# A change to a kernel

A Trainium2 kernel in raw Bass. Each change is traced through the code before it is run; then its result is given, and at the end why.

## The inputs

From the reference program:

~~~python
D_MODEL = 1024
BATCH = 1
SEQ = 256
DEPTH = 2
HEAD_DIM = 64
NSA_HEADS = 8
NSA_KV_HEADS = 2
NSA_GROUP = NSA_HEADS // NSA_KV_HEADS
MOBA_HEADS = 8
MIX_WIDTH = (NSA_HEADS + MOBA_HEADS) * HEAD_DIM
ROT_DIM = HEAD_DIM // 4
ROPE_THETA = 500000.0
CMP_LEN = 32
CMP_STRIDE = 16
CMP_HIDDEN = 256
SLC_BLOCK = 64
SLC_TOPN = 16
WINDOW = 512
MOBA_BLOCK = 256
MOBA_TOPK = 3
Q_BLOCK = 128
SLC_CHUNK = 128
MOBA_CHUNK = 32
D_FF = 2816
EPS = 1e-6
NEG = -1e30
FORCE_BONUS = 1e4
NSA_Q_COLS = NSA_HEADS * HEAD_DIM
NSA_KV_COLS = 3 * 2 * NSA_KV_HEADS * HEAD_DIM
NSA_GATE_COLS = NSA_HEADS * 3
MOBA_COLS = 3 * MOBA_HEADS * HEAD_DIM
IN_COLS = NSA_Q_COLS + NSA_KV_COLS + NSA_GATE_COLS + MOBA_COLS
RW_HEADS = 8
RW_HEAD_DIM = 64
RW_WIDTH = RW_HEADS * RW_HEAD_DIM
RW_DECAY_RANK = 64
RW_ICLR_RANK = 64
RW_GATE_RANK = 128
RW_COLS = 3 * RW_WIDTH + RW_DECAY_RANK + RW_ICLR_RANK + RW_GATE_RANK
RW_GN_EPS = 64e-5
RET_HEADS = 4
RET_QK_DIM = 64
RET_V_DIM = 128
RET_CHUNK = 128
def setup_inputs(seed=0):
    out = dict(first_inputs(seed))
    for name, value in second_inputs(seed + 1).items():
        if name != "x":
            out[name + "_2"] = value
    return out
def setup_inputs(seed=0):
    import zlib
    import numpy as np
    out = dict(_drawn_inputs(seed))
    spreads = {}
    factors = {'norm_ffn1': 3.579,
     'norm_mix': 4.318,
     'pos_ck': 8.0,
     'norm_ffn2': 4.128,
     'rw_w_up_2': 8.0,
     'rw_a0_2': 6.018,
     'rw_k_k_2': 4.867,
     'rw_k_a_2': 4.236,
     'rw_lnx_g_2': 5.402,
     'rw_lnx_b_2': 8.0,
     'sg_ln_g_2': 6.443,
     'sg_ln_b_2': 23.897,
     'ffn_conv_b_2': 4.942,
     'sg_b_2': 3.03}
    for name, (base, spread) in spreads.items():
        noise = np.random.default_rng([zlib.crc32(name.encode()), seed]).standard_normal(out[name].shape)
        drawn = base * np.exp(spread * noise) if base else spread * noise
        out[name] = __import__('jax').numpy.asarray(drawn.astype(out[name].dtype))
    for name, factor in factors.items():
        out[name] = (out[name] * factor).astype(out[name].dtype)
    return out
~~~

## The kernel

This version passes the check below. Parts that the changes do not touch are left out, as marked.

~~~python
from collections import Counter
from contextlib import ExitStack
import concourse.bass as bass
import numpy as np
from concourse import mybir
F32 = mybir.dt.float32
ALU = mybir.AluOpType
ACT = mybir.ActivationFunctionType
AX = mybir.AxisListType.X
P = 128
D = 1024
KT = D // P
S = 256
# ... lines 14 to 59 left out
    at, place = 0, {}
# ... lines 61 to 78 left out
def norm_scalar(act, c, ph, t, before=None):
# ... lines 80 to 134 left out
NORM_COUNTS = dict(sumsq_ready=4, sum_ready=2, root_ready=2, rstd_ready=2, h_ready=4, turned=4, hT_high=4, hT_ready=4)
# ... lines 136 to 151 left out
class FfnMemory:
    def __init__(self, at, name, place):
        part = KT * FF_W
        def block(kind, col):
            return at(f"{name}_{kind}_{col}", col, [P, part], F32R if "split" in kind else F32)[:]
        self.hT = at(f"{name}_hT_split", place["hT"], [P, 2, KT, S], F32R)
        self.act = at(f"{name}_act_split", place["act"], [P, 2, 2, 2, S], F32R)
        self.arrived = [[block(f"arrived_gate_up{slot}", col) for col in cols] for slot, cols in enumerate(place["arrived"])]
        self.arrived_down = block("arrived_down", place["arrived_down"])
        self.parts = [[[block(f"split_gate_up{slot}", col) for col in cols] for cols in place["parts"][slot]] for slot in range(2)]
        self.down_parts = [[block("split_down", col) for col in cols] for cols in place["down_parts"]]
        if "taps" in place:
            self.taps = at(f"{name}_taps", place["taps"], [P, 2, CONV_W])
def blocks(first, *shape):
    width = KT * FF_W
    if not shape:
        return first
    step = width * int(np.prod(shape[1:]))
    return [blocks(first + n * step, *shape[1:]) for n in range(shape[0])]
def ffn_phase(nc, c, phase, mem, gain, weights, factor=0.5, conv=None, turn_banks=FIRST_BANKS, same_as=None):
# ... lines 172 to 176 left out
    hT_parts, act_parts = mem.hT, mem.act
# ... lines 178 to 180 left out
    w = [[split(mem.parts if part < 2 else mem.down_parts, part, slot) for slot in range(2)] for part in range(3)]
    hT = (hT_parts[:, 0], hT_parts[:, 1])
    act_high, act_low = act_parts[:, 0], act_parts[:, 1]
    acts = c.work[:, 0:4 * S].rearrange("p (s f n) -> p s f n", s=2, f=2)
    if conv is not None:
        conv_buf = c.h[:].rearrange("p t (a b n) -> p t a b n", a=2, b=2)
        taps = mem.taps
# ... lines 188 to 193 left out
    def tap(slot, which, f, j):
        at = (which * 2 + f) * 4 + j
        return taps[:, slot, at:at + 1]
    def arrived(part, slot):
        return mem.arrived_down if part == 2 else mem.arrived[slot][part]
    def flat(a):
        return a.rearrange("p k n -> p (k n)")
    def sync(sp):
        def load_gu(i, slot, reuse):
            if reuse:
                sp.wait_ge(s["gu_split"], n0["gu_split"] + i * 2 - 2)
            for part in range(2):
                sp.dma_start(arrived(part, slot), weights[bass.ds(i * (3 * P) + part * P, P), :]
                             ).then_inc(s[gu_loaded[part][slot]], 16)
        def load_down(i, slot, reuse):
            if reuse:
                sp.wait_ge(s["down_split"], n0["down_split"] + i)
            sp.dma_start(arrived(2, slot), weights[bass.ds(i * (3 * P) + 2 * P, P), :]).then_inc(s["down"], 16)
        def load_taps(i, slot, reuse):
            if conv is not None:
                if reuse:
                    sp.wait_ge(s["act_ready"], n0["act_ready"] + i * 2 - 2)
                sp.dma_start(taps[:, slot], conv[bass.ds(i * P, P), :]).then_inc(taps_loaded[slot], 16)
# ... lines 217 to 241 left out
    def scalar(act):
        def high_part(i, slot, n_loads, reuse, part):
# ... lines 244 to 246 left out
            act.activation(flat(w[part][slot][0]), arrived(part, slot), ACT.Copy).then_inc(s["gu_high"], 1)
# ... lines 248 to 250 left out
        def high_down(i, slot, reuse):
# ... lines 252 to 254 left out
            act.activation(flat(w[2][slot][0]), arrived(2, slot), ACT.Copy).then_inc(s["down_high"], 1)
# ... lines 256 to 289 left out
        turned_high_scalar(act, c, turn_banks, ph, hT[0])
# ... lines 291 to 309 left out
    def low_part(dve, i, slot, part):
        dve.wait_ge(s["gu_high"], n0["gu_high"] + (i * 2 + part + (1 if ph.prev else 0)))
        high, low = w[part][slot]
        dve.tensor_tensor(flat(low), arrived(part, slot), plain(flat(high)), ALU.subtract).then_inc(s["gu_split"], 1)
# ... lines 314 to 318 left out
    def vector(dve):
# ... lines 320 to 322 left out
        def low_down(i, slot):
            dve.wait_ge(s["down_high"], n0["down_high"] + i + 1)
            high, low = w[2][slot]
            dve.tensor_tensor(flat(low), arrived(2, slot), plain(flat(high)), ALU.subtract).then_inc(s["down_split"], 1)
# ... lines 327 to 357 left out
        def first_gate(f, low_done):
            cols = slice(f * P, (f + 1) * P)
            value = arrived(0, 0).rearrange("p (k n) -> p k n", k=KT)[:, :, cols]
# ... lines 361 to 364 left out
        if ph.prev:
            turned_low_vector(dve, c, turn_banks, ph, hT[0], hT[1])
        else:
# ... lines 368 to 371 left out
            turned_low_vector(dve, c, turn_banks, ph, hT[0], hT[1])
# ... lines 373 to 399 left out
    def tensor(pe):
# ... lines 401 to 403 left out
        def hidden(i, slot, first=False):
            for f in range(2):
                bank = c.ps[2 * slot + f]
                for part in range(2):
# ... lines 408 to 414 left out
                    for k in range(KT):
                        if first and f == 0 and part == 0 and k in (0, KT // 2):
                            pe.wait_ge(s["hT_ready"], n0["hT_ready"] + (3 if k == 0 else 4))
                        last = matmul3(pe, bank[:, part * S:(part + 1) * S],
                                       (high[:, k, f * P:(f + 1) * P], low[:, k, f * P:(f + 1) * P]),
                                       (hT[0][:, k, :], hT[1][:, k, :]), k == 0, k == KT - 1)
# ... lines 421 to 475 left out
    def count_first():
        ph.counts.update(dict(gu_high=2 * N_CHUNK) if ph.prev else dict(gu_high=2 * N_CHUNK - 1, first_high=2, first_low=1))
# ... lines 478 to 483 left out
UNIT = KT * 2 * P
class Ring:
    def __init__(self, ph, used, use_counts, arrived, parts):
        self.arrived, self.parts = arrived, parts
        self.s, self.n0, self.used, self.use_counts = ph.s, ph.n0, used, use_counts
    def load(self, sp, n, src):
# ... lines 490 to 492 left out
        sp.dma_start(self.arrived[n % RING][:, 0:width], src).then_inc(self.s[f"unit{n % RING}"], 16)
    def high(self, eng, n, width=UNIT, part=None):
# ... lines 495 to 498 left out
        eng.activation(self.parts[n % RING][0][:, cols], self.arrived[n % RING][:, cols], ACT.Copy
                       ).then_inc(self.s["unit_high"], 4 if part is None else 1)
    def low(self, eng, n, width=UNIT, part=None):
# ... lines 502 to 504 left out
        last = eng.tensor_tensor(self.parts[slot][1][:, cols], self.arrived[slot][:, cols],
                                 plain(self.parts[slot][0][:, cols]), ALU.subtract)
        if part in (None, 3):
            last.then_inc(self.s["unit_split"], 1)
    def operand(self, n, first, width):
        return tuple(self.parts[n % RING][lo][:, first:first + width] for lo in range(2))
RING_NAMES = " unit0 unit1 unit2 unit_high unit_split"
def both(parts, *index):
    return tuple(parts[(slice(None), lo, *index)] for lo in range(2))
# ... lines 514 to 518 left out
def first_map(nc, c):
    def at(name, col, shape, dtype=F32):
        return nc.alloc_sbuf_tensor_at(name, shape, dtype, offset=FIRST_BASE + 4 * col)
    c.ffn = FfnMemory(at, "ffn", dict(hT=32, act=4128, arrived_down=6176, arrived=(blocks(9200, 2), blocks(23152, 2)),
                                      parts=(blocks(13296, 2, 2), blocks(27248, 2, 2)), down_parts=blocks(35440, 2, 2)))
# ... lines 524 to 535 left out
    widths = (UNIT, UNIT, W_UNIT)
    c.units_arrived = [at(f"mixer_arrived{n}", col, [P, w]) for n, (col, w) in enumerate(zip((23152, 25200, 43632), widths))]
    c.units_parts = [[at(f"mixer_parts{n}_{lo}", col + lo * w, [P, w], F32R)[:] for lo in range(2)] for n, (col, w) in enumerate(zip((27248, 31344, 35440), widths))]
# ... lines 539 to 572 left out
NSA_COUNTS = dict(gain_loaded=16, unit0=96, unit1=80, unit2=80, pos_loaded=32, wc1_loaded=32, wc2_loaded=64,
# ... lines 574 to 579 left out
def nsa_phase(nc, c, gain, w_in, pos, w_c1, w_c2, w_out, same_as=None):
# ... lines 581 to 595 left out
    last_job = [max(i for i, job in enumerate(jobs) if job[0] == u) for u in range(N_IN)]
    ring = Ring(ph, "projected", [last + 1 for last in last_job] + [N_JOBS + 1], c.units_arrived, c.units_parts)
    rotated_jobs = [i for i, j in enumerate(jobs) if j[2] == "rotate"]
    at = 0
# ... lines 600 to 614 left out
    parts = [c.branch_rows[:, b] for b in range(3)]
# ... lines 616 to 651 left out
    PIECE_AT = {u: p for p, u in enumerate(u for u in range(MOBA) if u % 4 != 3)}
# ... lines 653 to 663 left out
        prev, before = ph.prev.s, ph.prev.n0
        ph.prev.free_gain(sp)
        load_gain(sp, c, gain, s["gain_loaded"])
        at = 0
# ... lines 668 to 687 left out
    def scalar(act):
# ... lines 689 to 704 left out
        def exponent(u):
            keys = (units[u][0] + 1) * P
            col = column(*units[u])
# ... lines 708 to 710 left out
            act.activation(probs[u % (LAG + 1)][:, 0:keys], scores[u % 3][:, 0:keys], ACT.Exp, scale=-1.0,
                           bias=low[:, col:col + 1], accum_out=total[:, col:col + 1]).then_inc(s["exp_ready"], 1)
# ... lines 713 to 755 left out
    def vector(dve):
# ... lines 757 to 818 left out
        def compressed_sums():
# ... lines 820 to 824 left out
            for t in range(NT):
                col = column(t, 0, 0)
                last = dve.tensor_reduce(total[:, col:col + NH], cp4[:, t], AX, ALU.add)
# ... lines 828 to 848 left out
        def read_branch(t, b):
            if b == 0:
                dve.wait_ge(s["cmp_summed"], n0["cmp_summed"] + t + 1)
            dve.tensor_tensor(parts[b].rearrange("p (h d) -> p h d", d=DH),
# ... lines 853 to 855 left out
        def sum_branches(t):
            dve.wait_ge(s["branch_read"], n0["branch_read"] + BRANCH_ORDER.index((t, 2)) + 1)
            step(dve.tensor_tensor(parts[0], parts[0], parts[1], ALU.add))
            dve.tensor_tensor(o[:, t, 0:Q_COLS], parts[0], parts[2], ALU.add).then_inc(s["nsa_done"], 1)
# ... lines 860 to 866 left out
        def mask(u):
            t, b, h = units[u]
            keys = (t + 1) * P
            col = column(t, b, h)
# ... lines 871 to 873 left out
            dve.tensor_tensor_reduce(scores[u % 3][:, 0:keys], score_place(u), c.causal[:, S - keys:S],
                                     -SCALE, 3e38, ALU.add, ALU.min, low[:, col:col + 1]).then_inc(s["masked"], 1)
# ... lines 876 to 936 left out
    def tensor(pe):
# ... lines 938 to 951 left out
        def turned_job(i, ks):
            unit, col, _, _ = jobs[i]
            n_cols = WI_UNITS[unit][1]
            for k in ks:
                if i == 0 and k == KT // 2:
                    pe.wait_ge(s["hT_ready"], n0["hT_ready"] + 4)
                last = matmul3(pe, job_bank(i)[:, 0:S], ring.operand(unit, k * n_cols + col, P), both(c.hT_parts, k),
# ... lines 959 to 1157 left out
        self.of = {key: self.sb[:, at:at + n] for key, (at, n) in place.items()}
# ... lines 1159 to 1210 left out
def first_block(nc, c, c2, a, start, tables2, out):
# ... lines 1212 to 1217 left out
        before.nxt, ph.prev = ph, before
# ... lines 1219 to 1238 left out
    def rw_project(l):
        return rw_project_phase(nc, c2, a["norm1_g_2"][l], a["w_in_2"][l], a["vectors"][l], a["rw_w_up_2"][l],
                                a["rw_a_up_2"][l], a["rw_g_up_2"][l], halves[l], a["mix_w"][l],
                                (c2.first_arrived, c2.units_arrived)[l], (c2.first_parts, c2.units_parts)[l],
# ... lines 1243 to 1318 left out
        sp.dma_start(rows, gain.unsqueeze(0).to_broadcast([P, D])).then_inc(s["gain_loaded"], 16)
    def vector_norm(dve, t):
        inverse_root(dve, c, ph, t)
        if t == 0:
            dve.wait_ge(s["gain_loaded"], 16)
        for half in range(2):
            cols = slice(half * D // 2, (half + 1) * D // 2)
            dve.scalar_tensor_tensor(c.x[:, t, cols], c.x[:, t, cols], c.stat[:, 4 + t:5 + t], rows[:, cols],
                                     ALU.mult, ALU.mult).then_inc(s["residual_done"], 1)
    ph.load, ph.vector_norm = load, vector_norm
    return ph
RW_W, RW_GATE = 512, 128
HALF = RW_W // NT
RW_T = 14
PAIRS = 4
RW_COLS = RW_T * P
RET_H, RET_V = 4, 128
RET_OFF = RW_COLS
SG_OFF = RET_OFF + 2 * RET_H * DH + 2 * RET_H * RET_V
SG_W = 512
GATE_OFF = SG_OFF + 2 * SG_W
BR_W, N_BRANCH = 512, 3
DECAY = float(np.exp(-0.5))
LEVELS = 7
UNITS = 2 * NH
MIX_COLS = KT * P + 4 * P
PROJECT_COLS = [512, 768, 1536, 0, 256, 1024, 1280] + list(range(RET_OFF, GATE_OFF, 2 * P))
CONV_W = 16
def second_constants():
    c = {}
    half = DH // 2
    inv = (1.0 / (np.float32(10000.0) ** np.linspace(0.0, 1.0, half, dtype=np.float32))).astype(np.float32)
    ang = np.arange(S, dtype=np.float32)[:, None] * inv[None, :]
    cos, sin, swap = np.ones((P, S), np.float32), np.zeros((P, S), np.float32), np.zeros((P, P), np.float32)
    for base in (0, DH):
        for i in range(half):
            for d, src, sign in ((base + i, base + i + half, -1), (base + i + half, base + i, 1)):
                cos[d], sin[d] = np.cos(ang[:, i]), sign * np.sin(ang[:, i])
                swap[src, d] = 1
    c["ret_swap"], c["ret_cos"], c["ret_sin"] = swap, cos, sin
    gamma = 1.0 - 2.0 ** (-5.0 - np.arange(RET_H))
    j, i = np.arange(P)[:, None], np.arange(S)[None, :]
    for h in range(RET_H):
        first = np.where(i >= j, gamma[h] ** np.maximum(i - j, 0), 0)
        c[f"ret_decay{h}"] = np.concatenate([first, first[:, :P]], 1).astype(np.float32)
    s, t = np.arange(P)[:, None], np.arange(P)[None, :]
    before, until = (s < t).astype(np.float32), (s <= t).astype(np.float32)
    c["rw_mask"] = np.concatenate([before, until, before, until], 1)
    c["rw_mask_t"] = np.ascontiguousarray(before.T)
    for level in range(LEVELS):
        b = 2**level
        low = ((s // (2 * b) == t // (2 * b)) & (s % (2 * b) >= b) & (t % (2 * b) < b)).astype(np.float32)
        c[f"level{level}"] = low
    c["level0_t"] = np.ascontiguousarray(c["level0"].T)
    c["same_head"] = (s // DH == t // DH).astype(np.float32)
    c["head_pair"] = (s // DH == np.arange(2)[None, :]).astype(np.float32)
    c["rw_eps"] = np.full((P, 1), 64e-5, np.float32)
    c["ones"] = np.ones((P, P), np.float32)
    return c
SECOND_BASE = 58112
def second_map(nc, c):
    def at(name, col, shape, dtype=F32):
        return nc.alloc_sbuf_tensor_at(name, shape, dtype, offset=SECOND_BASE + 4 * col)
    c.hT_parts = at("normed_T_parts", 0, [P, 2, KT, S], F32R)
    c.vecs = at("vectors", 4096, [P, 40])
    c.mu, c.w0, c.a0, c.k_k, c.k_a, c.r_k = (c.vecs[:, a:b] for a, b in
                                             ((0, 14), (14, 18), (18, 22), (22, 26), (26, 30), (30, 34)))
    c.low_rank = at("low_rank", 4136, [P, 2 * RW_W])
    c.vt = at("rw_v_tokens", 5160, [P, NT, RW_W])
    c.ret_rot = at("ret_rot", 6184, [P, 4, S])
    c.ret_v = at("ret_v", 7208, [P, NT, RET_H * RET_V])
    c.ret_g = at("ret_g", 8232, [P, NT, RET_H * RET_V])
    c.st = at("row_stats", 9256, [P, 64])
    kept = at("rw_kept", 9320, [P, 4, PAIRS * S])
    c.gt = at("rw_g_tokens", 13416, [P, NT, RW_W])
    c.bonus = at("rw_bonus", 14440, [P, NT, NH])
    c.rw_small = at("rw_small", 14456, [P, 3, PAIRS, NT])
    LOCAL = 14480
    local = at("rw_local", LOCAL, [P, 8, PAIRS * S])
    c.rw = [local[:, n] for n in range(6)] + [kept[:, n] for n in range(4)] + [local[:, n] for n in (6, 7)]
# ... lines 1399 to 1408 stand in the diff
    c.z_t = at("inverse_T", LOCAL + 6144, [P, UNITS, P])[:]
    c.inner = at("inner", LOCAL + 8192, [P, 2, 512])
    c.rhs0 = at("rw_rhs", LOCAL + 9216, [P, RW_W])
    c.z = at("inverse", 37584, [P, UNITS, P])[:]
# ... lines 1413 to 1425 stand in the diff
    def __init__(self, c, s, layer):
        self.arrived, self.parts, self.s, self.layer = c.half_arrived, c.half_parts, s, layer
    def loads_of(self, n):
        in_layer = len(range(n % RING, N_HALF_UNITS, RING))
        return 16 * (self.layer * in_layer + n // RING + 1)
    def split_of(self, n):
        return self.layer * N_HALF_UNITS + n + 1
    def used_of(self, n):
        return self.layer * (N_HALF_UNITS - RING) + n + 1
    def load(self, sp, n, src):
        if n >= RING:
            sp.wait_ge(self.s["half_split"], self.split_of(n - RING))
        sp.dma_start(self.arrived[n % RING], src).then_inc(self.s[f"half{n % RING}"], 16)
    def high(self, act, n):
        act.wait_ge(self.s[f"half{n % RING}"], self.loads_of(n))
        if n >= RING:
            act.wait_ge(self.s["used"], self.used_of(n - RING))
        act.activation(self.parts[n % RING][:, 0], self.arrived[n % RING], ACT.Copy).then_inc(self.s["half_high"], 1)
    def low(self, dve, n):
        dve.wait_ge(self.s["half_high"], self.split_of(n))
        high, low = both(self.parts[n % RING])
        dve.tensor_tensor(low, self.arrived[n % RING], plain(high), ALU.subtract).then_inc(self.s["half_split"], 1)
    def operand(self, n, first, width):
        return tuple(self.parts[n % RING][:, lo, first:first + width] for lo in range(2))
def rw_project_phase(nc, c, gain, w_in, vecs, w_up, a_up, g_up, halves, mix_w, arrived, parts, half_after):
    ph = Phase(nc, "rw_project", "gain_loaded vecs_loaded low_loaded "
                               "projected copied keep_ready mixed "
                               "thin_ready small_ready z_ready act_step kk_ready heads_summed norm_ready "
                               "swapped rotated v_turned v_copied rk_ready bonus_ready g_ready "
                               "dve_step centred exps_ready" + NORM_NAMES + RING_NAMES)
    s = ph.s
    jobs = [(n // 2, n % 2 * P, "rw", to) for n, to in enumerate(
        [(K_, j) for j in range(4)] + [("thin", j) for j in range(2)] + [(which, j) for which in (R_, V_) for j in range(4)])]
    jobs += [(7 + j // 2, j % 2 * P, "ret", j) for j in range(4)]
    jobs += [(9 + n, 0, kind, n % 2) for n, kind in enumerate("ret_v ret_v ret_g ret_g sg_u sg_u sg_v sg_v".split())]
    N_UNITS = len(PROJECT_COLS)
    last_job = [max(i for i, job in enumerate(jobs) if job[0] == u) for u in range(N_UNITS)]
    ring = Ring(ph, "projected", [last + 1 for last in last_job], arrived, parts)
    mu_of = {K_: 4, R_: 0, V_: 8, "thin": 12}
    N_RW = 14
    rw = c.rw
    rw3 = [a.rearrange("p (j n) -> p j n", j=PAIRS) for a in rw]
    rw4 = [a.rearrange("p (j c n) -> p j c n", j=PAIRS, c=NT) for a in rw]
    kr = c.kr.rearrange("p j c (x n) -> p j c x n", x=2)
    sg = c.h[:].rearrange("p t (x n) -> p t x n", x=2)
    own = c.st[:, 0:N_RW]
    def mixed_place(to):
        which, j = to
        return c.thin[:, j, :] if which == "thin" else rw3[which][:, j]
    def mix_column(to):
        m = mu_of[to[0]] + to[1]
        return slice(m, m + 1)
    def sync(sp):
        prev, before = ph.prev.s, ph.prev.n0
        ph.prev.free_gain(sp)
        load_gain(sp, c, gain, s["gain_loaded"])
        sp.wait_ge(prev["hidden_ready"], before["hidden_ready"] + 2 * N_CHUNK - 2)
        for n in range(N_UNITS):
            ring.load(sp, n, w_in[n * P:(n + 1) * P, :])
            if n == 1:
                sp.wait_ge(prev["down_split"], before["down_split"] + N_CHUNK)
                sp.wait_ge(prev["act_ready"], before["act_ready"] + 2 * N_CHUNK)
                sp.dma_start(c.vecs[:, 0:34], vecs).then_inc(s["vecs_loaded"], 16)
                if ph.final:
                    ph.final.load(sp)
                    ph.tables.load(sp)
                sp.wait_ge(prev["bank_done"], before["bank_done"] + 2 * NT)
            if n == 2:
                sp.dma_start(c.low_rank[0:DH, 0:RW_W], w_up).then_inc(s["low_loaded"], 16)
                sp.dma_start(c.low_rank[DH:P, 0:RW_W], a_up).then_inc(s["low_loaded"], 16)
                sp.dma_start(c.low_rank[:, RW_W:], g_up).then_inc(s["low_loaded"], 16)
        for n, unit in enumerate(half_after):
            sp.wait_ge(s["unit_split"], unit + 1)
            halves.load(sp, n, mix_w[n * P:(n + 1) * P, :])
    def scalar(act):
        act.wait_ge(ph.prev.s["gu_split"], ph.prev.n0["gu_split"] + 2 * N_CHUNK)
        n_early = 1
        for n in range(n_early):
            ring.high(act, n)
        root_table(act, c)
# ... lines 1506 to 1669 left out
    def tensor(pe):
        turn_tensor(pe, c, FIRST_BANKS, ph)
        pe.wait_ge(s["hT_ready"], 3)
        def project(lo, hi, after=None):
            for i in range(lo, hi):
                unit, col, kind, to = jobs[i]
# ... lines 1676 to 1681 left out
                if kind in ("rw", "ret"):
                    for k in range(KT):
                        if i == 0 and k == KT // 2:
                            pe.wait_ge(s["hT_ready"], 4)
                        last = matmul3(pe, bank[:, 0:S], ring.operand(unit, k * S + col, P), both(c.hT_parts, k),
# ... lines 1687 to 1759 left out
HALF_UNIT = D
# ... lines 1761 to 1771 left out
def scan_mix_phase(nc, c, lnx_g, lnx_b, sg_ln_g, sg_ln_b, sg_w, sg_b, ring, mix_w):
# ... lines 1773 to 1809 left out
    place = {piece: m for m, piece in enumerate(PIECES)}
# ... lines 1811 to 1825 left out
    def sync(sp):
        sp.dma_start(ws, sg_w.rearrange("g i j -> i g j")).then_inc(s["ws_loaded"], 16)
        for i, v in enumerate((sg_ln_g, sg_ln_b)):
# ... lines 1829 to 1831 left out
        for n in range(RING, N_HALF_UNITS):
            ring.load(sp, n, mix_w[n * P:(n + 1) * P, :])
            if n == 8:
                sp.wait_ge(s["sg_done"], NT)
                for i, v in enumerate((lnx_g, lnx_b)):
# ... lines 1837 to 2161 left out
    def tensor(pe):
# ... lines 2163 to 2315 left out
        for i, which in enumerate((BH, KH)):
# ... lines 2317 to 2439 left out
def second_block(nc, c, a, out, halves, rw_project):
    for l in range(DEPTH):
# ... lines 2442 to 2444 left out
        conv_ffn = ffn_phase(nc, c, "conv_ffn", c.conv_ffn, a["norm2_g_2"][l], a["conv_ffn"][l], 1.0, a["conv"][l])
        last = l + 1 == DEPTH
        project = final_norm_phase(nc, c, "final", a["final_g_2"], out) if last else rw_project(l + 1)
        scan_mix.nxt, conv_ffn.prev = conv_ffn, scan_mix
        conv_ffn.nxt, project.prev = project, conv_ffn
        with nc.Block() as block:
            @block.sync
            def _(sp):
                scan_mix.sync(sp)
                conv_ffn.sync(sp)
# ... lines 2455 to 2459 left out
            def _(act):
                scan_mix.scalar(act)
                conv_ffn.scalar(act)
                project.scalar(act)
            @block.vector
            def _(dve):
                scan_mix.vector(dve)
                conv_ffn.vector(dve)
# ... lines 2468 to 2470 left out
            def _(pe):
                scan_mix.tensor(pe)
                conv_ffn.tensor(pe)
                if not last:
                    project.tensor(pe)
        end_phases(nc, scan_mix, conv_ffn, project)
# ... lines 2477 to 2483 left out
def laid_out(a):
# ... lines 2485 to 2490 left out
    a["w_in"] = np.concatenate([by_partition(w_in[:, :, col:col + n]) for col, n in WI_UNITS], 2)
# ... lines 2492 to 2507 left out
    a["mix_w"] = np.concatenate([half.reshape(DEPTH, P, HALF_UNIT) for half in halves], 1)
    a["w_in_2"] = np.concatenate([by_partition(a["w_in_2"][:, :, col:col + 2 * P]) for col in PROJECT_COLS], 1)
# ... lines 2510 to 2514 left out
    a["conv_ffn"] = chunked(up[:, :, :D_FF], up[:, :, D_FF:], a.pop("ffn_w_down_2"))
# ... lines 2516 to 2528 left out
~~~

## The check

Each version is built for the chip and then run in the instruction-level simulator with its race detector on. The run must end, and the outputs must be finite and agree with the reference within bounds. A version can fail by a data race, a semaphore race, a deadlock, NaN or inf, wrong values, a read of memory that it has not written, or a refusal by the build. The simulator fills memory that was never written with NaN and refuses most reads of bytes that still belong to an earlier tile. The race detector takes semaphore waits and drains, with what follows from them, as order. Queue order serves between TensorE's matmuls and transposes, except in the row-tile case below; on another engine it does not order a compute instruction's write after an earlier compute instruction's read, whatever the distance. It also counts as data races, when nothing orders them, two engines on one PSUM bank and 32-partition quadrant, reads included; two matmuls from different row tiles of one tiling mode into one bank and quadrant; and two Pool instructions in which different Q7 cores both read or both write the same 16 partitions, the cores being counted from each operand's start partition. A wait on an engine's compute instruction covers its earlier compute instructions. Most reads of SBUF or PSUM bytes last written under another tensor's name are refused, padding included.

## Change 1, to the kernel above

~~~diff
--- before.py
+++ after.py
@@ -1399,10 +1399,10 @@
     c.kr = kept[:, 2:4].rearrange("p a n -> p (a n)").rearrange("p (j c n) -> p j c n", j=PAIRS, c=NT)
     c.ret_raw = at("ret_raw", LOCAL + 8192, [P, 4, S])
     c.thin = at("thin", LOCAL + 9224, [P, 2, S])
-    c.units_arrived = [at(f"rw_project_arrived{n}", col, [P, UNIT])[:] for n, col in enumerate((36560, 38608, 40656))]
+    c.units_arrived = [at(f"rw_project_arrived{n}", col, [P, UNIT])[:] for n, col in enumerate((36656, 38704, 40752))]
     c.units_parts = [[at(f"rw_project_parts{n}_{lo}", col, [P, UNIT], F32R)[:] for lo, col in enumerate(cols)]
                      for n, cols in enumerate(((24272, 26320), (28368, 34512), (30416, 32464)))]
-    c.first_arrived = [at(f"first_project_arrived{n}", col, [P, UNIT])[:] for n, col in enumerate((28368, 40656, 36560))]
+    c.first_arrived = [at(f"first_project_arrived{n}", col, [P, UNIT])[:] for n, col in enumerate((28368, 40752, 36560))]
     c.first_parts = [[at(f"first_project_parts{n}_{lo}", col, [P, UNIT], F32R)[:] for lo, col in enumerate(cols)]
                      for n, cols in enumerate(((24272, 26320), (38608, 34512), (30416, 32464)))]
     c.pairs_of = at("pairs", LOCAL, [P, UNITS, 3 * P])[:]
@@ -1413,13 +1413,13 @@
     c.low = at("level_rows", 39632, [P, 2, 512])
     c.a_rows = at("a_rows", 34512, [P, UNITS, P])[:]
     c.y_parts = at("branches_T", 26320, [P, 2, 2, 4, S], F32R)
-    c.half_arrived = [at(f"mix_arrived{n}", col, [P, HALF_UNIT])[:] for n, col in enumerate((40656, 41680, 36560))]
+    c.half_arrived = [at(f"mix_arrived{n}", col, [P, HALF_UNIT])[:] for n, col in enumerate((40752, 41776, 36560))]
     c.half_parts = [at(f"mix_parts{n}", col, [P, 2, HALF_UNIT], F32R) for n, col in enumerate((30416, 32464, 24272))]
     c.y_rw_parts = at("rw_T_parts", 7208, [P, 2, 4, S], F32R)
     c.merged_parts = at("merged_parts", LOCAL, [P, 2, KT, S], F32R)
-    c.conv_ffn = FfnMemory(at, "conv_ffn", dict(hT=18560, act=40656, arrived=(blocks(8272, 2), blocks(26320, 2)), arrived_down=12368,
-                                                parts=(blocks(80, 2, 2), ((36560, 38608), (24272, 34512))),
-                                                down_parts=((14464, 16512), (30416, 32464)), taps=22672))
+    c.conv_ffn = FfnMemory(at, "conv_ffn", dict(hT=18656, act=30432, arrived=(blocks(8240, 2), blocks(26320, 2)), arrived_down=12368,
+                                                parts=(blocks(48, 2, 2), ((36656, 38704), (24240, 40752))),
+                                                down_parts=((14512, 16560), (32560, 34608)), taps=22752))
 R_, K_, V_, A_, LW, KK, BH, KH, KR, KR2, E1, E2 = range(12)
 class HalfUnits:
     NAMES = "half0 half1 half2 half_high half_split used"
~~~

### Trace

1. Hunk one: `units_arrived` moves by +96 columns, from (36560, 38608, 40656) to (36656, 38704, 40752), and `first_arrived[1]` moves from 40656 to 40752. Hunk two: `half_arrived` 0 and 1 move to 40752 and 41776. In `conv_ffn`, hT moves 18560→18656, act 40656→30432, arrived slot 0 8272→8240, parts slot 0 80→48, parts slot 1 to ((36656, 38704), (24240, 40752)), down_parts to ((14512, 16560), (32560, 34608)) and taps to 22752. No semaphore or PSUM bank changes.

2. Space. The highest end is 40752+2048 = 42800 columns, so 58112 + 4·42800 = 229312 bytes. 224 KiB is 229376, leaving 64 bytes. The Trainium skill's SBUF page gives 224 KiB active on trn2; the old end, 228928, was already past 208 KiB, so the scratch is not taken from this top. It fits.

3. Does conv_ffn overlap itself? With 2048-column blocks:
- parts slot 0 at 48–8240, arrived slot 0 at 8240–12336, arrived_down at 12368–14416;
- down high (both slots) at 14512–18608, hT at 18656–22752, taps at 22752–22784;
- slot 1 part 0 low at 24240–26288, arrived slot 1 at 26320–30416, act at 30432–32480;
- down low (both slots) at 32560–36656, slot 1 high (both parts) at 36656–40752, slot 1 part 1 low at 40752–42800.

Every boundary is clear.

4. Do the project and mix buffers overlap among themselves? `units_arrived` covers 36656–42800, while `units_parts` ends at 36560. For the first layer, arrived is 28368–30416, 40752–42800 and 36560–38608; parts 1 is 38608–40656 and 34512–36560. Half 0 and half 1 exactly fill 40752–42800, the same arrived slot as before. Half 2, 36560–37584, lies in arrived slot 0 plus a free gap (or in `first_arrived[2]`). `z` at 37584–39632 and `low` at 39632–40656 miss all three halves. Clear.

5. scan_mix into conv_ffn. The early DMA targets, arrived slot 0 and taps, touch the same older buffers as before: `ret_g`/`y_rw_parts`, `st` and `kept` for the first, `inner`/`ret_raw` for the second. Their hidden waits therefore guard the same accesses. Parts slot 0 likewise keeps its overlaps, among them those with `vecs`, `low_rank`, `vt`, `ret_rot` and `ret_v`.

6. New overlap: hT's last 80 columns lie over `inner` (22672–22752). hT is filled from this phase's norm, which follows the mix output and hence the scan that feeds it. act now lies over half_parts 0 and 1; it is produced after `hidden`, whose second half waits `pe.wait_ge(s["hT_ready"], ... 4)`, and that follows all mix matmuls. These close by data flow.

7. New overlap: part 1 low of slot 1 lies over half_arrived 0 and 1. `low_part` waits `gu_high` for chunk 1. Part 0 low of slot 1 lies over half_parts 2, which the mix matmuls read. The mix matmuls follow `half_split`, which the halves' low reads increment. The guard of part 0 low is on omitted lines, but that overlap is old. Down slot 1 also takes `a_rows` and 96 columns of half_arrived 2, both finished before the mix ends.

8. conv_ffn into the next project. The sync wait is `hidden_ready` ≥ 2·11−2 = 20, so chunks 0–9 are hidden and slot 1 gate/up is free. Unit 0 loads 36656–38704 and unit 1 loads 38704–40752: exactly slot 1 high, both parts. Unit 2 goes to 40752, also slot 1, after `bank_done`. The early `ring.high(act, 0)` writes 24272–26320, inside slot 1 part 0 low plus a gap. `vecs`, 4096–4130, lies in slot 0 part 1 high and waits `act_ready` ≥ 22.

9. Suspicion: unit 1 low, 34512–36560, used to cover slot 1 part 1 low, free after hidden 9. It now covers down slot 1 low and the last 96 columns of down slot 0 low, read by the down matmuls of chunks 9 and 10. `n_early = 1` keeps the printed early work to unit 0. The later place of unit 1 is on omitted lines.

10. Check against the first project, which calls the same function. The two maps differ by 3136 columns, (58112 − 45568) / 4. First parts 1 low, 34512, is then 37648 in `first_map`: over down slot 1 high and the start of down slot 0 low, the latter read by chunk 10, the last. So unit 1's low already has to follow all down matmuls in that call, and the printed structure has no layer branch there. `first_arrived[1]` becomes 43888, still past the ffn's end at 43632.

11. Names: each arrived block is DMA-filled before its reads, and each part block is written through its own view before use. hT and act keep their writers. No stale-name read follows.

12. Forecast: a consistent repacking that passes. The riskiest access is unit 1's low over down slot 1; `n_early = 1`, with the first layer's stricter overlap, closes it. The residual risk is on omitted lines.

Verdict before the run: it passes the check (chance of passing: 82 in 100).

### Result

The version passed the check. It also gave the right result on a Trainium2 chip.

## Why change 1 passed

A near version failed with a data race:

~~~text
RaceCondition: Single-core race (core 0)
WRITE(first_project_parts1_0_121) without proper synchronization with prior op WRITE(first_project_arrived2_118) that updates rw_project_unit2 to 16, but this WRITE only waited on rw_project_unit2 >= 0. The prior op is SDMA packets on HWDGE queue of SP (qSPDynamicHW) engines 0,1,2,3,4,5,6,7,8,9,10,11,12,13,14,15 (#196 on engine 0).
[cut]
~~~

From that version to this one:

~~~diff
--- before.py
+++ after.py
@@ -1403,5 +1403,5 @@
     c.units_parts = [[at(f"rw_project_parts{n}_{lo}", col, [P, UNIT], F32R)[:] for lo, col in enumerate(cols)]
                      for n, cols in enumerate(((24272, 26320), (28368, 34512), (30416, 32464)))]
-    c.first_arrived = [at(f"first_project_arrived{n}", col, [P, UNIT])[:] for n, col in enumerate((28368, 40752, 36656))]
+    c.first_arrived = [at(f"first_project_arrived{n}", col, [P, UNIT])[:] for n, col in enumerate((28368, 40752, 36560))]
     c.first_parts = [[at(f"first_project_parts{n}_{lo}", col, [P, UNIT], F32R)[:] for lo, col in enumerate(cols)]
                      for n, cols in enumerate(((24272, 26320), (38608, 34512), (30416, 32464)))]
~~~

The first projection runs out of `first_arrived` and `first_parts`, and their blocks of 2048 columns must tile without sharing a byte. In the passing version they run 24272–28368 (parts 0), 28368–30416 (arrived 0), 30416–34512 (parts 2), 34512–36560 (parts 1 low), 36560–38608 (arrived 2), 38608–40656 (parts 1 high) and 40752–42800 (arrived 1). Only `first_arrived[1]` moves. Keeping `first_arrived[2]` at 36560 makes it end exactly where parts 1 high begins.

The near version put that slot at 36656, the number used for `units_arrived[0]`. It then covered 36656–38704, 96 columns into parts 1 high. The message names this pair: the write of `first_project_parts1_0` against the SP queue's DMA into `first_project_arrived2`, with `rw_project_unit2` waited on only to 0. The high copy of unit 1 has no reason to wait for unit 2's load, so only disjoint addresses keep the two apart.

The deciding rule, that a compute write to bytes which an SP-queue DMA writes needs a semaphore order with that DMA, comes from the message. The DMA skill page agrees that only the full completion count shows that data has landed. The 96-column shift fits `units_arrived` because `units_parts` has nothing between 36560 and 42800.

The trace in hindsight. The deciding step is 4, which lists "36560–38608; parts 1 is 38608–40656" and so closes the boundary that the near version broke. Step 12 ranks another access, unit 1's low part, as riskiest. 

One gap: `units_parts[2]` (30416–34512) now lies over act (30432–32480) and part of down slot 0 low, and no step says so. The printed wait on `bank_done` before unit 2's load likely closes it.

Steps 6, 7, 9 and 10 rested partly on omitted lines: the norm's order, the guard of part 0 low, unit 1's later place and the shift between the maps. The pass shows that no fault came of them in the check, and the chip run gave the right result.

To carry over. When buffers at hand-set addresses are shifted, list every block's start and end for each alternative layout separately, since the same shift can fit one layout and overlap a neighbour in another. Where a DMA load and another unit's copy have no semaphore between them, their ranges must not meet at all.
